# A change to a kernel

A Trainium2 kernel in raw Bass. Each change is traced through the code before it is run; then its result is given, and at the end why.

## The inputs

From the reference program:

~~~python
D_MODEL = 1024
BATCH = 1
SEQ = 256
DEPTH = 2
CHUNK = 64
Q_BLOCK = 128
HEAD_DIM = 64
FOX_HEADS = 12
FOX_WIDTH = FOX_HEADS * HEAD_DIM
DIFF_HEADS = 6
DIFF_QK_WIDTH = DIFF_HEADS * 2 * HEAD_DIM
DIFF_V_DIM = 2 * HEAD_DIM
DIFF_V_WIDTH = DIFF_HEADS * DIFF_V_DIM
MEM_HEADS = 4
MEM_WIDTH = MEM_HEADS * HEAD_DIM
MEM_TOKENS = 256
MIX_WIDTH = FOX_WIDTH + MEM_WIDTH
ROPE_THETA = 500000.0
ROT_DIM = HEAD_DIM // 4
D_FF = 256 * ((8 * D_MODEL // 3 + 255) // 256)
N_EXPERTS = 8
TOP_K = 2
EXPERT_FF = 7 * D_MODEL // 2
N_A = DEPTH // 2
N_B = DEPTH - N_A
N_DENSE = (DEPTH + 1) // 2
N_MOE = DEPTH // 2
EPS = 1e-5
MAX_START = 4096
kernel_name = "yoco_fox_diffattn_mem_moe_trunk"
_drawn_inputs = setup_inputs
def setup_inputs(seed: int = 0) -> dict:
    key = jax.random.key(seed)
    ks = jax.random.split(key, 26)
    f32 = jnp.float32
    def w(k, shape, fan_in):
        return jax.random.normal(k, shape, f32) * (fan_in ** -0.5)
    def gain(k, shape):
        return 1.0 + 0.02 * jax.random.normal(k, shape, f32)
    start = jax.random.randint(ks[2], (BATCH, 1), 0, MAX_START, dtype=jnp.int32)
    positions = start + jnp.arange(SEQ, dtype=jnp.int32)[None, :]
    a_cols = 3 * FOX_WIDTH + FOX_HEADS + MEM_WIDTH
    return {
        "x": jax.random.normal(ks[0], (BATCH, SEQ, D_MODEL), f32),
        "mem": jax.random.normal(ks[1], (BATCH, MEM_TOKENS, D_MODEL), f32),
        "positions": positions,
        "mix_norm_g": gain(ks[3], (DEPTH, D_MODEL)),
        "ffn_norm_g": gain(ks[4], (DEPTH, D_MODEL)),
        "mem_norm_g": gain(ks[5], (DEPTH, D_MODEL)),
        "w_mem_kv": w(ks[6], (DEPTH, D_MODEL, 2 * MEM_WIDTH), D_MODEL),
        "w_out": w(ks[7], (DEPTH, MIX_WIDTH, D_MODEL), MIX_WIDTH),
        "w_in_a": w(ks[8], (N_A, D_MODEL, a_cols), D_MODEL),
        "b_forget": 0.1 * jax.random.normal(ks[9], (N_A, FOX_HEADS), f32),
        "w_q_b": w(ks[10], (N_B, D_MODEL, DIFF_QK_WIDTH + MEM_WIDTH), D_MODEL),
        "lambda_q1": 0.1 * jax.random.normal(ks[11], (N_B, HEAD_DIM), f32),
        "lambda_k1": 0.1 * jax.random.normal(ks[12], (N_B, HEAD_DIM), f32),
        "lambda_q2": 0.1 * jax.random.normal(ks[13], (N_B, HEAD_DIM), f32),
        "lambda_k2": 0.1 * jax.random.normal(ks[14], (N_B, HEAD_DIM), f32),
        "subln_g": gain(ks[15], (N_B, DIFF_V_DIM)),
        "kv_norm_g": gain(ks[16], (D_MODEL,)),
        "w_kv_shared": w(ks[17], (D_MODEL, DIFF_QK_WIDTH + DIFF_V_WIDTH), D_MODEL),
        "w_gate_up_dense": w(ks[18], (N_DENSE, D_MODEL, 2 * D_FF), D_MODEL),
        "w_down_dense": w(ks[19], (N_DENSE, D_FF, D_MODEL), D_FF),
        "w_router": w(ks[20], (N_MOE, D_MODEL, N_EXPERTS), D_MODEL),
        "w_gate_up_moe": w(ks[21], (N_MOE, N_EXPERTS, D_MODEL, 2 * EXPERT_FF), D_MODEL),
        "w_down_moe": w(ks[22], (N_MOE, N_EXPERTS, EXPERT_FF, D_MODEL), EXPERT_FF),
        "final_norm_g": gain(ks[23], (D_MODEL,)),
    }
def setup_inputs(seed=0):
    import zlib
    import numpy as np
    out = dict(_drawn_inputs(seed))
    spreads = {}
    factors = {'mem_norm_g': 5.764,
     'subln_g': 18.918,
     'kv_norm_g': 2.936,
     'final_norm_g': 8.448,
     'ffn_norm_g': 3.191}
    for name, (base, spread) in spreads.items():
        noise = np.random.default_rng([zlib.crc32(name.encode()), seed]).standard_normal(out[name].shape)
        drawn = base * np.exp(spread * noise) if base else spread * noise
        out[name] = __import__('jax').numpy.asarray(drawn.astype(out[name].dtype))
    for name, factor in factors.items():
        out[name] = (out[name] * factor).astype(out[name].dtype)
    return out
~~~

## The kernel

This version passes the check below. Parts that the changes do not touch are left out, as marked.

~~~python
import math
from contextlib import ExitStack
import concourse.bass as bass
from concourse import mybir
import numpy as np
P = 128
F32, F32R, BF16 = mybir.dt.float32, mybir.dt.float32r, mybir.dt.bfloat16
I32, U32 = mybir.dt.int32, mybir.dt.uint32
ALU, ACT, AX = mybir.AluOpType, mybir.ActivationFunctionType, mybir.AxisListType
D, SEQ, MEM = 1024, 256, 256
KC = D // P
NT = SEQ // P
HD = 64
FOX_H, DIFF_H, MEM_H = 12, 6, 4
FOX_W, MEM_W = FOX_H * HD, MEM_H * HD
DV = 2 * HD
D_FF, N_EXP, E_FF = 2816, 8, 3584
ROT = 16
HALF = ROT // 2
# ... lines 20 to 24 left out
UNIT = 2048
RAW, SPLIT = 6, 3
AHEAD = 4
WIDE = 256
PROJ = ([("mk", 0), ("mv", 0), ("qm", 0)]
# ... lines 30 to 42 left out
EXTRAS = [U_MOE + MOE_UNITS * (N_EXP - 1) + pos for pos in (2, 8, 14, 20)]
# ... lines 44 to 54 left out
HEADS0 = [("mem", h) for h in range(MEM_H)] + [("fox", h) for h in range(FOX_H)]
# ... lines 56 to 65 left out
MEM_SPANS = ((0, 0, MEM), (1, MEM, 2 * MEM))
SELF_SPANS = ((1, 0, SEQ), (0, SEQ, SEQ + P))
def spans_of(kind):
    return MEM_SPANS if kind == "mem" else SELF_SPANS
# ... lines 70 to 131 left out
def build(nc, x, mem, positions, mix_norm_g, ffn_norm_g, mem_norm_g, w_mem_kv, w_out, w_in_a, b_forget, w_q_b,
          lambda_q1, lambda_k1, lambda_q2, lambda_k2, subln_g, kv_norm_g, w_kv_shared, w_gate_up_dense,
          w_down_dense, w_router, w_gate_up_moe, w_down_moe, final_norm_g, out):
    with ExitStack() as ctx:
        def sb(name, shape, dt=F32):
            return ctx.enter_context(nc.sbuf_tensor(name, shape, dt))
        def sem(name):
            return ctx.enter_context(nc.semaphore(name))
        raw = sb("raw", [P, RAW, UNIT])
        whi = sb("whi", [P, SPLIT, UNIT], F32R)
        wlo = sb("wlo", [P, SPLIT, UNIT], F32R)
        X = sb("X", [P, NT, D])
        hn = sb("hn", [P, NT, D])
        gain = sb("gain", [P, D])
        op_hi = [sb(f"op_hi{i}", [P, KC, SEQ], F32R) for i in range(2)]
        op_lo = [sb(f"op_lo{i}", [P, KC, SEQ], F32R) for i in range(2)]
        tok = sb("tok", [P, NT, D])
        attn = sb("attn", [P, len(EXTRAS) - 1, UNIT])
        def part(i, lo, hi, chunks):
            return attn[:, i, lo:hi].rearrange("p (c n) -> p c n", c=chunks)
        qT, kT, v = part(0, 0, 2 * FOX_W, 6), part(1, 0, 2 * FOX_W, 6), part(2, 0, 2 * FOX_W, NT)
        qmT = part(0, 2 * FOX_W, UNIT, 2)
        mkT = [sb("mkT0", [P, 2, MEM]), part(1, 2 * FOX_W, UNIT, 2)]
        mv = [sb("mv0", [P, 2, MEM_W]), part(2, 2 * FOX_W, UNIT, 2)]
        extra_slot = [attn[:, i, :] for i in range(len(EXTRAS) - 1)] + [tok[:].rearrange("p t d -> p (t d)")]
        gain_row = [gain[0:1, :], attn[0:1, 2, 0:D]]
        prob = [sb(f"prob{i}", [P, 512]) for i in range(AHEAD)]
# ... lines 159 to 162 left out
        gate_act, h2 = prob[0:2], probT[0:2]
        slot_oh = sb("slot_oh", [P, NT, P], F32R)
        slot_ohT = sb("slot_ohT", [P, SEQ], F32R)
        mix_gain = attn[:, 2, 0:D]
        small_T = prob[3][0:FOX_H, 0:SEQ]
        spare = [prob[0], prob[1], prob[2], probT[0]]
        y_last = prob[3]
        xT = [prob[1], prob[2], prob[3], probT[1]]
        spare6 = [prob[0], probT[0], prob[0], probT[0]]
        xg_hi, xg_lo = op_hi[1][:, :, 0:P], op_lo[1][:, :, 0:P]
        ye_hi, ye_lo = op_hi[1][:, :, P:2 * P], op_lo[1][:, :, P:2 * P]
        ident = sb("ident", [P, P])
        ident_bf = sb("ident_bf", [P, P], BF16)
        upper = sb("upper", [P, SEQ])
# ... lines 177 to 181 left out
        small_w = sb("small_w", [P, KC, FOX_H])
        small_hi = sb("small_hi", [P, KC, FOX_H], F32R)
        small_lo = sb("small_lo", [P, KC, FOX_H], F32R)
        router_w = sb("router_w", [P, KC, N_EXP])
        router_g = sb("router_g", [P, KC])
        b_f = sb("b_f", [P, FOX_H])
        subln = sb("subln", [P, DV])
        lam_v = attn[:, 1, 2 * FOX_W:2 * FOX_W + 4 * HD].rearrange("p (a n) -> p a n", a=4)
# ... lines 190 to 192 left out
        inv_f = sb("inv_f", [P, HALF])
        ang = sb("ang", [P, 3, NT, HALF])
        cosv = sb("cosv", [P, NT, HALF])
        sinv = sb("sinv", [P, NT, HALF])
        turn = sb("turn", [P, NT, HALF])
        rot = tok[:, :, FOX_W + DV:D].rearrange("p t (a h n) -> p a t h n", a=4, h=4)
        stat = sb("stat", [P, 8, 4, NT])
# ... lines 200 to 207 stand in the diff
        o_sq = tok[:, :, FOX_W:FOX_W + DV]
        o_ss = sb("o_ss", [P, 4, NT * DIFF_H])
        top = sb("top", [P, NT, 8])
        top_i = sb("top_i", [P, NT, 8], U32)
        top_f = sb("top_f", [P, NT, 8])
        gates = sb("gates", [P, NT, 4])
        oh = sb("oh", [P, 2, NT, N_EXP])
        comb = sb("comb", [P, NT, N_EXP])
        member = sb("member", [P, NT, N_EXP + 1])
        member_bf = sb("member_bf", [P, NT, N_EXP], BF16)
        rank = sb("rank", [P, NT, N_EXP + 1])
        iota8 = sb("iota8", [P, N_EXP])
        tok_f = sb("tok_f", [P, NT, 2])
        tok_id = sb("tok_id", [P, NT, 2], F32R)
# ... lines 222 to 227 stand in the diff
        known = sb("known", [P, 2, NT])
        share = sb("share", [P, 2, NT])
        back_of = sb("back_of", [P, 2, NT], I32)
        over = sb("over", [P, 2])
        over_i = sb("over_i", [P, 1], I32)
        bank = [ctx.enter_context(nc.psum_tensor(f"bank{i}", [P, 512], F32)) for i in range(8)]
# ... lines 234 to 247 left out
        consts = sem("consts")
        scale_ready, tok_ready = sem("scale_ready"), sem("tok_ready")
        router_in, router_ready = sem("router_in"), sem("router_ready")
        xT_act, xT_dve = sem("xT_act"), sem("xT_dve")
        ident_ready = sem("ident_ready")
        masks = sem("masks")
# ... lines 254 to 260 stand in the diff
        tr_ready = sem("tr_ready")
        fill_hi = sem("fill_hi")
        fill_lo = sem("fill_lo")
        proj_out = sem("proj_out")
        flT_ready, flT_out = sem("flT_ready"), sem("flT_out")
        fl_ready, fl_sum, fl_ln, logf_ready = sem("fl_ready"), sem("fl_sum"), sem("fl_ln"), sem("logf_ready")
        cum_ready, ncum_ready = sem("cum_ready"), sem("ncum_ready")
# ... lines 268 to 271 left out
        score_ready = sem("score_ready")
        rowmax = sem("rowmax")
        exp_done = sem("exp_done")
        prob_ready = sem("prob_ready")
        pT_ready = sem("pT_ready")
# ... lines 277 to 301 left out
        def rows(w):
            return w.rearrange("(k p) n -> p k n", p=P)
        mem_kv_v = [rows(w_mem_kv[i]) for i in range(2)]
        in_a_v, q_b_v, kv_v = rows(w_in_a[0]), rows(w_q_b[0]), rows(w_kv_shared)
        out_v = [rows(w_out[i]) for i in range(2)]
        gu_v, down_v = rows(w_gate_up_dense[0]), rows(w_down_dense[0])
        def proj_source(p):
# ... lines 309 to 313 left out
            if what in ("q", "k", "v"):
                c += FOX_W * "qkv".index(what)
                return in_a_v[:, :, c:c + WIDE]
            if what == "qm" and i == 0:
                return in_a_v[:, :, 3 * FOX_W + FOX_H:3 * FOX_W + FOX_H + MEM_W]
            if what == "qm":
                return q_b_v[:, :, FOX_W:FOX_W + MEM_W]
            if what == "rows":
# ... lines 322 to 343 left out
        def _(sp):
            def load(c, turns, src, shape):
# ... lines 346 to 354 left out
                sp.dma_start(dst, src).then_inc(landed, 16)
            for t in range(NT):
                sp.dma_start(tok[:, t, :], mem[0, P * t:P * (t + 1), :]).then_inc(mem_in[t], 16)
            for p in range(P_KV):
                load(unit_of(p), 0, proj_source(p), 2 if PROJ[p][0] == "rows" else KC)
                if p == 0:
                    sp.dma_start(X[:], x[0].rearrange("(t p) d -> p t d", p=P)).then_inc(x_in, 16)
            def ffn_load(kind, j, turns=0, moved=0):
                c = U_FFN + ffn_pos(kind, j)
                if kind == "D":
                    src = down_v[:, bass.ds(2 * (j + moved), 2), :]
# ... lines 366 to 378 left out
            def expert_loads(ps):
                def expert(e, extra=False):
# ... lines 381 to 384 left out
                    def go(kind, j):
                        for a in range(2):
                            c = base + moe_pos(kind, j, a)
                            if kind == "D":
                                src = dn_e[:, 4 * j + 2 * a:4 * j + 2 * a + 2, :]
                            else:
                                col = (E_FF if kind == "U" else 0) + 512 * j
                                src = gu_e[:, 4 * a:4 * a + 4, col:col + 512]
                            if extra == is_extra(c):
                                load(c, turns, src, 2 if kind == "D" else 4)
# ... lines 395 to 419 left out
        def _(pool):
            gains = [mem_norm_g[0], mix_norm_g[0], mem_norm_g[1], ffn_norm_g[0], kv_norm_g, mix_norm_g[1],
                     ffn_norm_g[1], final_norm_g]
            def load_gain(n, applied):
                pool.wait_ge(hn_ready, applied)
                g = gains[n].rearrange("(a d) -> a d", a=1)
                pool.dma_start(gain[:], g.to_broadcast([P, D])).then_inc(gain_in, 16)
            g = nc.gpsimd
            g.memset(ones_row, 1.0).then_inc(ones_ready, 1)
            g.memset(ident[:], 0.0).then_inc(masks, 1)
            g.memset(warm[:], 1.0).then_inc(masks, 1)
            pool.wait_ge(masks, 2)
            g.affine_select(out=ident[:], in_=ident[:], compare_op=ALU.not_equal, fill=1.0, base=0,
                            pattern=[[-1, P]], channel_multiplier=1).then_inc(ident_ready, 1)
            g.memset(upper[:], 1.0).then_inc(masks, 1)
            g.memset(ones_bf[:], 1.0).then_inc(masks, 1)
            g.memset(causal[:], 0.0).then_inc(masks, 1)
            g.memset(chunked[:], 0.0).then_inc(masks, 1)
            pool.wait_ge(masks, 6)
            g.affine_select(out=upper[:], in_=upper[:], compare_op=ALU.is_ge, fill=0.0, base=0,
                            pattern=[[1, SEQ]], channel_multiplier=-1).then_inc(masks, 1)
            g.affine_select(out=causal[:], in_=causal[:], compare_op=ALU.is_ge, fill=NEG, base=0,
                            pattern=[[-1, P]], channel_multiplier=1).then_inc(masks, 1)
            g.affine_select(out=chunked[:], in_=chunked[:], compare_op=ALU.is_ge, fill=NEG, base=-HD,
                            pattern=[[0, HD]], channel_multiplier=1).then_inc(masks, 1)
            pool.wait_ge(masks, 9)
            pool.wait_ge(ident_ready, 1)
            g.tensor_copy(ident_bf[:], ident[:]).then_inc(masks, 1)
            g.tensor_copy(upper_bf[:], upper[:, 0:P]).then_inc(masks, 1)
            g.iota(iota8[:], pattern=[[1, N_EXP]], base=0, channel_multiplier=0,
                   allow_small_or_imprecise_dtypes=True).then_inc(masks, 1)
            for i in range(HALF):
# ... lines 452 to 459 stand in the diff
                (b_f[:], b_forget[0:1, :].to_broadcast([P, FOX_H])),
                (subln[:], subln_g[0:1, :].to_broadcast([P, DV])),
                (pos_i[:], positions[0].rearrange("(t p) -> p t", p=P)),
            ] + [(lam_v[:, i, :], l[0:1, :].to_broadcast([P, HD]))
                 for i, l in enumerate((lambda_q1, lambda_k1, lambda_q2, lambda_k2))]
            assert len(smalls) == N_SMALL
            pool.wait_ge(raw_in[2], 16)
            pool.wait_ge(x_in, 16)
            with nc.allow_non_contiguous_dma("small columns"):
                for dst, src in smalls:
# ... lines 470 to 480 stand in the diff
                   allow_small_or_imprecise_dtypes=True).then_inc(slots_ready, 1)
            pool.wait_ge(pv_ready, N0)
            pool.dma_start(mix_gain, mix_norm_g[1:2, :].to_broadcast([P, D])).then_inc(mix_gain_in, 16)
            load_gain(4, 16)
            pool.wait_ge(mix_gain_in, 16)
            pool.wait_ge(gain_in, 16 * 2)
            for n, dst, g1 in ((4, hn, gain[:]), (5, tok, mix_gain)):
                for h in range(2):
                    cols = slice(512 * h, 512 * (h + 1))
                    pool.wait_ge(x_added, 3 + h)
                    g.tensor_tensor(dst[:, 1, cols], X[:, 1, cols], g1[:, cols], ALU.mult).then_inc(kv_gained, 1)
            pool.wait_ge(kv_gained, 4)
            load_gain(6, 22)
            pool.wait_ge(gain_in, 16 * 3)
            for t in range(NT):
                pool.wait_ge(x_out, 6 + 2 * t)
                g.tensor_tensor(hn[:, t, :], X[:, t, :], gain[:], ALU.mult).then_inc(hn_gained, 1)
            pool.wait_ge(hn_gained, NT)
            load_gain(7, 28)
# ... lines 500 to 518 left out
            for t in range(NT):
                pool.wait_ge(norm_ss, norm_count(7, t))
                g.tensor_tensor(hn[:, t, 512:D], X[:, t, 512:D], gain[:, 512:D], ALU.mult).then_inc(hn_gained, 1)
        @block.scalar
        def _(act):
            a = nc.scalar
            own = [0]
            def step(ins):
                own[0] += 1
                ins.then_inc(act_step, 1)
                act.wait_ge(act_step, own[0])
            def split_hi(c, turns=0):
                if is_extra(c):
                    src = extra_slot[EXTRAS.index(c)]
                    act.wait_ge(extra_in[EXTRAS.index(c)], 16)
                else:
                    r = ring(c)
                    src = raw[:, r % RAW, :]
# ... lines 537 to 539 left out
                a.copy(whi[:, c % SPLIT, :], src).then_inc(hi_ready, 1)
            def sqrt_table():
                a.activation(warm[:], warm[:], ACT.Sqrt)
            def square_piece(t, cols, i, dst=spare):
                return a.activation(dst[2 * t + i][:], X[:, t, cols], ACT.Square, accum_out=ss_part[:, t, i:i + 1])
# ... lines 545 to 547 left out
            def norm_squares(n, src, ready):
                if n:
                    act.wait_ge(tr_ready, 4 * n)
                for t in range(NT):
                    act.wait_ge(ready[min(t, len(ready) - 1)], 16)
                    a.activation(hn[:, t, :], src[:, t, :], ACT.Square,
                                 accum_out=stat[:, n, 0, t:t + 1]).then_inc(norm_ss, 1)
# ... lines 555 to 579 left out
            act.wait_ge(ident_ready, 1)
# ... lines 581 to 584 left out
            norm_squares(1, X, [x_in])
            split_until(3)
            norm_fill_hi(1)
            split_until(4)
            act.wait_ge(small_in, 16 * N_SMALL)
            a.copy(small_hi[:], small_w[:]).then_inc(small_hi_ready, 1)
# ... lines 591 to 603 stand in the diff
                act.wait_ge(pT_ready, s + 1)
                if s >= 2:
                    act.wait_ge(pv_ready, s - 1)
                a.copy(probT[s % 2][:, 0:w], bank[2][:, 0:w]).then_inc(pT_out, 1)
            def pair_hi0(pr):
                act.wait_ge(pv_ready, 2 * pr + 2)
                a.copy(op_hi[FILL_BUF[2]][:, pair_chunk(pr), :],
                       bank[3][:, 0:SEQ]).then_inc(fill_hi, 1)
# ... lines 612 to 616 left out
            step(a.activation(fg[:, 1], fg[:, 1], ACT.Exp))
            a.activation(fg[:, 1], fg[:, 1], ACT.Ln, bias=1.0).then_inc(fl_ln, 1)
            for s in range(N0 + 1):
# ... lines 620 to 628 left out
                if s == 10:
                    act.wait_ge(lam_ready, 1)
                    a.activation(lam[:, 2:4], lam[:, 0:2], ACT.Exp).then_inc(lam_exp, 1)
# ... lines 632 to 642 left out
            def exp1(g):
                act.wait_ge(rowmax, S1 + g + 1)
                act.wait_ge(pT_ready, R1 + (head_of(g - AHEAD) + 1 if g >= AHEAD else 0))
                pr, b = prob[g % AHEAD], bank[g % 2]
                for t, c0, c1 in spans_of(SETS1[g][0]):
                    ins = a.activation(pr[:, c0:c1], b[:, c0:c1], ACT.Exp, bias=negm[:, S1 + g, t:t + 1],
                                       accum_out=rsum[:, S1 + g, t:t + 1])
                ins.then_inc(exp_done, 1)
            def copy1(i):
                w = 512 if HEADS1[i][0] == "mem" else 384
                act.wait_ge(pT_ready, R1 + i + 1)
# ... lines 654 to 656 left out
            def mem_pair_hi(pr):
                act.wait_ge(pv_ready, R1 + 2 * pr + 2)
                a.copy(y1(op_hi, 6 + pr), bank[3][:, 0:SEQ]).then_inc(fill_hi, 1)
            def head_squares(h):
# ... lines 661 to 663 left out
                for t in range(NT):
                    i = 4 * (h // 2) + 2 * t + h % 2
                    ins = a.activation(o_sq[:, t, :], tok[:, t, DV * h:DV * (h + 1)], ACT.Square,
                                       accum_out=o_ss[:, 0, i:i + 1])
# ... lines 668 to 713 left out
            for n in (4, 5):
# ... lines 715 to 717 left out
                a.activation(dst[:, 1, :], dst[:, 1, :], ACT.Copy, scale=stat[:, 4, 3, 1:2]).then_inc(hn_ready, 2)
# ... lines 719 to 754 left out
            def scale_rows(t):
                act.wait_ge(hn_gained, t + 1)
                act.wait_ge(scale_ready, t + 1)
                a.activation(hn[:, t, :], hn[:, t, :], ACT.Copy, scale=stat[:, 6, 3, t:t + 1]).then_inc(hn_ready, 2)
            def gate_exps():
                act.wait_ge(top_ready, 1)
                a.activation(gates[:, :, 1], gates[:, :, 0], ACT.Exp).then_inc(gate_exp, 1)
# ... lines 762 to 772 left out
            def experts_act(ps):
# ... lines 774 to 796 left out
                def one_hot_T(e):
                    act.wait_ge(tb_ready, tb + turn * e + tb_count(ps, "oneT"))
                    a.copy(slot_ohT[:], bank[tb_bank(ps, "oneT")][:, 0:SEQ]).then_inc(ohT_out, 1)
# ... lines 800 to 870 left out
            for t in range(NT):
                act.wait_ge(last_scale, t + 1)
                act.wait_ge(hn_gained, NT + t + 1)
                a.activation(hn[:, t, 512:D], hn[:, t, 512:D], ACT.Copy,
                             scale=stat[:, 7, 3, t:t + 1]).then_inc(hn_done, 1)
        @block.vector
        def _(dve):
            d = nc.vector
            own = [0]
            def step(ins):
                own[0] += 1
                ins.then_inc(dve_step, 1)
                dve.wait_ge(dve_step, own[0])
            def split_lo(c, turns=0):
                dve.wait_ge(hi_ready, c + RAW * turns + 1)
                src = extra_slot[EXTRAS.index(c)] if is_extra(c) else raw[:, ring(c) % RAW, :]
                d.tensor_tensor(wlo[:, c % SPLIT, :], src, whi[:, c % SPLIT, :].bitcast(F32),
                                ALU.subtract).then_inc(lo_ready, 1)
# ... lines 889 to 892 left out
            def norm_mean(n, t, parts=0):
# ... lines 894 to 896 left out
                d.tensor_scalar(stat[:, n, 1, t:t + 1], stat[:, n, 0, t:t + 1], 1.0 / D, EPS, ALU.mult,
                                ALU.add).then_inc(norm_var, 1)
# ... lines 899 to 924 left out
            def sum_norm(n, banks, ready, counts, done):
                for q in range(4):
# ... lines 927 to 930 left out
                    d.tensor_tensor(X[:, t, cols], X[:, t, cols], bank[banks + q][:], ALU.add).then_inc(done, 1)
# ... lines 932 to 938 left out
            def norm_fill_lo(n, parts=range(4)):
                f = NORM_FILL[n]
                hi, lo = op_hi[FILL_BUF[f]], op_lo[FILL_BUF[f]]
                for g in parts:
                    t, h = g // 2, g % 2
                    dve.wait_ge(fill_hi, int(FILL[f]) - 3 + g)
                    d.tensor_tensor(lo[:, 4 * h:4 * h + 4, t * P:(t + 1) * P],
                                    bank[g][:].rearrange("p (c n) -> p c n", c=4),
                                    hi[:, 4 * h:4 * h + 4, t * P:(t + 1) * P].bitcast(F32),
                                    ALU.subtract).then_inc(fill_lo, 1)
# ... lines 949 to 973 left out
            norm_dve(1, X)
# ... lines 975 to 980 left out
            d.tensor_tensor(small_lo[:], small_w[:], small_hi[:].bitcast(F32), ALU.subtract).then_inc(small_lo_ready, 1)
            split_until(5)
            def lambda_dots():
# ... lines 984 to 986 left out
                d.tensor_reduce(lam[:, 0:2], lam4[:, :, 0, :], AX.X, ALU.add).then_inc(lam_ready, 1)
                d.tensor_scalar(subln[:], subln[:], 1.0 - LAM_INIT, None, ALU.mult)
            def forget_sums():
                dve.wait_ge(fl_ready, 1)
                for t in range(NT):
                    ins = d.tensor_tensor(fg[:, 0, t, :], bank[7][:, FOX_H * t:FOX_H * (t + 1)], b_f[:], ALU.add)
# ... lines 993 to 995 left out
            def forget_logs():
                dve.wait_ge(fl_ln, 1)
                dve.wait_ge(fl_sum, 1)
                d.scalar_tensor_tensor(out=fg[:, 2], in0=fg[:, 0], scalar=0.0, in1=fg[:, 1], op0=ALU.min,
                                       op1=ALU.subtract).then_inc(logf_ready, 1)
            def lambda_value():
                dve.wait_ge(lam_exp, 1)
                step(d.tensor_tensor(lam[:, 4:5], lam[:, 3:4], lam[:, 2:3], ALU.subtract))
                step(d.tensor_scalar(lam[:, 5:6], lam[:, 4:5], LAM_INIT, None, ALU.subtract))
# ... lines 1005 to 1012 left out
            def angles(w):
                two_pi = 2 * math.pi
                c1 = 6.28125
                c2 = float(np.float32(np.float64(two_pi - c1) * 2 ** 20 // 1 / 2 ** 20))
                c3 = float(np.float32(two_pi - c1 - c2))
                magic = float(3 * 2 ** 22)
                step(d.tensor_scalar(turn[:], ang[:, 0], 1.0 / two_pi, 0.25 * (w - 1), ALU.mult, ALU.add))
                step(d.tensor_scalar(turn[:], turn[:], magic, None, ALU.add))
                step(d.tensor_scalar(turn[:], turn[:], magic, None, ALU.subtract))
                prev = ang[:, 0]
                for c in (c1, c2, c3):
                    step(d.scalar_tensor_tensor(out=ang[:, w], in0=turn[:], scalar=-c, in1=prev, op0=ALU.mult,
                                                op1=ALU.add))
                    prev = ang[:, w]
                if w == 2:
                    step(d.tensor_scalar(ang[:, w], ang[:, w], math.pi / 2, None, ALU.add))
                ins = d.tensor_scalar(ang[:, w], ang[:, w], 3.1415925, -3.1415925, ALU.min, ALU.max)
                if w == 2:
# ... lines 1031 to 1048 stand in the diff
                step(d.reciprocal(rinv[:, s, :], rsum[:, s, :]))
                pr = prob[s % 3]
                for t, c0, c1 in spans_of(HEADS0[s][0]):
                    ins = d.tensor_scalar(pr[:, c0:c1], pr[:, c0:c1], rinv[:, s, t:t + 1], None, ALU.mult)
                ins.then_inc(prob_ready, 1)
            def pair_lo0(pr):
                c = pair_chunk(pr)
                dve.wait_ge(fill_hi, int(FILL[1]) + pr + 1)
                d.tensor_tensor(op_lo[FILL_BUF[2]][:, c, :], bank[3][:, 0:SEQ],
                                op_hi[FILL_BUF[2]][:, c, :].bitcast(F32), ALU.subtract).then_inc(fill_lo, 1)
# ... lines 1059 to 1074 stand in the diff
            split_until(7)
            normalise0(0)
            take(P_A)
            for s in range(N0 + 1):
                for u in ended_in(s):
                    if PROJ[u][0] != "rows":
# ... lines 1081 to 1106 left out
                if s == 11:
                    lambda_value()
                    dve.wait_ge(router_in, 32)
                    d.tensor_tensor(router_w[:], router_w[:], router_g[:].unsqueeze(2).to_broadcast([P, KC, N_EXP]),
# ... lines 1111 to 1119 left out
            def max1(g):
                dve.wait_ge(score_ready, S1 + g + 1)
                b = bank[g % 2]
                for t, c0, c1 in spans_of(SETS1[g][0]):
                    ins = d.tensor_reduce(negm[:, S1 + g, t:t + 1], b[:, c0:c1], AX.X, ALU.max, negate=True)
                ins.then_inc(rowmax, 1)
            def normalise1(i):
                kind, _ = HEADS1[i]
# ... lines 1128 to 1130 left out
                if kind == "diff":
                    step(d.reciprocal(rinv[:, g - 1:g + 1, :], rsum[:, g - 1:g + 1, :]))
                    p1, p2 = prob[(s - 1) % AHEAD], prob[s % AHEAD]
                    d.tensor_scalar(rinv[:, g, :], rinv[:, g, :], neg_lam, None, ALU.mult)
                    for t, c0, c1 in SELF_SPANS:
                        ins = d.tensor_scalar(p1[:, c0:c1], p1[:, c0:c1], rinv[:, g - 1, t:t + 1], None, ALU.mult)
# ... lines 1137 to 1149 left out
            def applied_dve(i):
                kind, h = HEADS1[i]
                if kind == "diff":
                    dve.wait_ge(pv_ready, R1 + i + 1)
                    d.tensor_copy(o4[:, :, h, :],
                                  bank[3][:, 0:SEQ].rearrange("p (t n) -> p t n", t=NT)).then_inc(o_out, 1)
                elif h % 2:
                    c = 6 + h // 2
                    dve.wait_ge(fill_hi, int(FILL[5]) + h // 2 + 1)
                    d.tensor_tensor(y1(op_lo, c), bank[3][:, 0:SEQ], y1(op_hi, c).bitcast(F32),
                                    ALU.subtract).then_inc(fill_lo, 1)
            def head_var(pr):
                dve.wait_ge(o_squared, 2 * pr + 2)
                d.tensor_scalar(o_ss[:, 1, 4 * pr:4 * pr + 4], o_ss[:, 0, 4 * pr:4 * pr + 4], 1.0 / DV, EPS, ALU.mult,
                                ALU.add).then_inc(o_var, 1)
# ... lines 1165 to 1174 left out
            def head_pair_lo(pr):
                dve.wait_ge(fill_hi, int(FILL[5]) + 3 + pr)
                d.tensor_tensor(op_lo[KV_BUF][:, 2 * pr:2 * pr + 2, :],
                                bank[OT_BANK[pr]][:].rearrange("p (c n) -> p c n", c=2),
                                op_hi[KV_BUF][:, 2 * pr:2 * pr + 2, :].bitcast(F32), ALU.subtract).then_inc(fill_lo, 1)
            def tile_fill_lo(n, t):
                hi, lo = op_hi[FILL_BUF1[n - 4]], op_lo[FILL_BUF1[n - 4]]
                for h in range(2):
                    dve.wait_ge(fill_hi, int(FILL[4]) + 4 * t + 2 * (n - 4) + h + 1)
                    d.tensor_tensor(lo[:, 4 * h:4 * h + 4, t * P:(t + 1) * P],
                                    bank[TR_BANK1[n - 4][t] + h][:].rearrange("p (c n) -> p c n", c=4),
                                    hi[:, 4 * h:4 * h + 4, t * P:(t + 1) * P].bitcast(F32),
                                    ALU.subtract).then_inc(fill_lo, 1)
            def add_tile(q):
                t, cols = q // 2, slice(512 * (q % 2), 512 * (q % 2 + 1))
                dve.wait_ge(*[(acc_ready, 4), (acc_ready, 5), (acc_ready, 6), (unit_used, U_KV)][q])
                d.tensor_tensor(X[:, t, cols], X[:, t, cols], bank[q][:], ALU.add).then_inc(x_added, 1)
            def rotate(p, count):
# ... lines 1193 to 1202 left out
                d.tensor_tensor(x2, rot[:, 2], rot[:, 3], ALU.add).then_inc(rot_ready, 1)
# ... lines 1204 to 1220 left out
            def ffn_h2_lo(j, moved=0):
                dve.wait_ge(h2_hi, j + 1 + moved)
                d.tensor_tensor(h2T_lo[j % 2][:], h2[j % 2][:], h2T_hi[j % 2][:].bitcast(F32),
                                ALU.subtract).then_inc(h2_lo, 1)
# ... lines 1225 to 1307 left out
            def add_rows(q):
                t, cols = q // 2, slice(512 * (q % 2), 512 * (q % 2 + 1))
                dve.wait_ge(*[(acc_ready, 7), (acc_ready, 8), (acc_ready, 9), (unit_used, U_MOE)][q])
                d.tensor_tensor(X[:, t, cols], X[:, t, cols], bank[4 + q][:], ALU.add).then_inc(x_out, 1)
# ... lines 1312 to 1338 left out
            d.tensor_tensor(member_bf[:], oh[:, 0], oh[:, 1], ALU.add).then_inc(member_ready, 1)
# ... lines 1340 to 1386 left out
            def experts_dve(ps):
# ... lines 1388 to 1399 left out
                def halves(use, count, hi, lo, ready, done):
                    for i in range(2):
                        dve.wait_ge(ready, count + i + 1)
                        b = bank[tb_bank(ps, f"gather{i}")] if use == "gather" else bank[i]
                        d.tensor_tensor(lo[:, 4 * i:4 * i + 4, :], b[:].rearrange("p (c n) -> p c n", c=4),
                                        hi[:, 4 * i:4 * i + 4, :].bitcast(F32), ALU.subtract).then_inc(done, 1)
                def output_lo(e):
                    halves("output", 2 * (yb + e) - 2, ye_hi, ye_lo, ye_hi_ready, ye_lo_ready)
                def add_back(e, i):
# ... lines 1409 to 1413 left out
                    d.scalar_tensor_tensor(out=X[:, t, cols], in0=bank[tb_bank(ps, f"back{i}")][:],
                                           scalar=comb[:, t, bass.ds(e - 1, 1)], in1=X[:, t, cols],
                                           op0=ALU.mult, op1=ALU.add).then_inc(x_added, 1)
                def add_stored(i, t):
                    dve.wait_ge(back_in, 16 * NT * (i + 1))
                    dve.wait_ge(x_added, 4 + NT * i)
                    d.scalar_tensor_tensor(out=X[:, t, :], in0=hn[:, t, :], scalar=share[:, i, t:t + 1],
                                           in1=X[:, t, :], op0=ALU.mult, op1=ALU.add).then_inc(x_added, 1)
                def expert(e, turns, first=False, final=False):
# ... lines 1423 to 1426 left out
                    def evac_T(j):
                        dve.wait_ge(h2_hi, hb + MOE_STEPS * e + j + 1)
                        d.tensor_tensor(h2T_lo[j % 2][:], bank[tb_bank(ps, f"T{j}")][:], h2T_hi[j % 2][:].bitcast(F32),
                                        ALU.subtract).then_inc(h2_lo, 1)
# ... lines 1431 to 1511 left out
            def close():
                dve.wait_ge(ye_hi_ready, 1)
                d.tensor_tensor(ye_lo[:, 0:4, :], bank[0][:].rearrange("p (c n) -> p c n", c=4),
                                ye_hi[:, 0:4, :].bitcast(F32), ALU.subtract).then_inc(ye_lo_ready, 1)
# ... lines 1516 to 1534 left out
        def _(pe):
# ... lines 1536 to 1571 left out
            def project(p, parts=(0, 1)):
                what, _ = PROJ[p]
# ... lines 1574 to 1601 left out
            def out_rows(p, parts=(0, 1), between=None):
                _, i = PROJ[p]
# ... lines 1604 to 1634 left out
            def small_product(dst, f, lo_col, hi_col):
                hi, lo = op_hi[FILL_BUF[f]], op_lo[FILL_BUF[f]]
                return product(dst[0:hi_col - lo_col, 0:SEQ],
                               [((small_hi[:, k, lo_col:hi_col], small_lo[:, k, lo_col:hi_col]),
                                 (hi[:, k, :], lo[:, k, :])) for k in range(KC)])
            def small_transposes(dst, n):
                for t in range(NT):
                    last = m.transpose(dst[:, n * t:n * (t + 1)], small_T[0:n, P * t:P * (t + 1)], ident[0:n, 0:n])
                return last
            def mem_scores(c, mk):
                for t in range(NT):
                    for i in range(2):
# ... lines 1647 to 1649 left out
                        if t == NT - 1:
                            mm.then_inc(score_ready, 1)
            def self_scores(c):
                for t, c0, c1 in SELF_SPANS:
                    for i in range(2):
                        rows_i = slice(HD * i, HD * (i + 1))
                        m.matmul(bank[i][:, c0:c1], qT[rows_i, c, P * t:P * (t + 1)], kT[rows_i, c, 0:c1 - c0],
# ... lines 1657 to 1669 stand in the diff
                if kind == "mem":
# ... lines 1671 to 1678 stand in the diff
            def transposes0(s):
                kind, _ = HEADS0[s]
                pe.wait_ge(prob_ready, s + 1)
                if s:
                    pe.wait_ge(pT_out, s)
                for i in range(4 if kind == "mem" else 3):
                    j = block_of(kind, i)
                    tr = m.transpose(bank[2][:, P * j:P * (j + 1)], prob[s % 3][:, P * i:P * (i + 1)], ident[:])
                tr.then_inc(pT_ready, 1)
            def values0_pair(s):
                kind, h = HEADS0[s]
                pr = s // 2
                pe.wait_ge(pT_out, s + 2)
                if kind == "fox" and h % 4 == 0:
# ... lines 1693 to 1696 left out
                val = v if kind == "fox" else mv[0]
                for k in range(2):
                    for i in range(2):
                        rows_i = slice(HD * i, HD * (i + 1))
                        cols = slice(HD * (h + i), HD * (h + i + 1))
                        q0 = P if kind == "fox" and k == 1 else 0
                        mm = m.matmul(b[rows_i, q0:SEQ], val[:, k, cols], probT[i][:, SEQ * k:SEQ * k + SEQ - q0],
# ... lines 1704 to 1706 left out
            def score1_pair(g):
# ... lines 1708 to 1715 left out
                if kind == "mem":
                    return mem_scores(c, mkT[1])
                self_scores(c)
                for i in range(2):
                    m.matmul(bank[i][:, P:SEQ + P].rearrange("p (t n) -> p t n", t=NT)[:, :, HD:P], ident_bf[:],
                             chunked[:].unsqueeze(1).to_broadcast([P, NT, HD]), start=False,
                             stop=True).then_inc(score_ready, 1)
            def transposes1(i):
                kind, _ = HEADS1[i]
# ... lines 1725 to 1729 left out
                src = prob[(last_set(i) - (kind == "diff")) % AHEAD]
                for c in range(4 if kind == "mem" else 3):
                    j = block_of(kind, c)
                    tr = m.transpose(bank[2][:, P * j:P * (j + 1)], src[:, P * c:P * (c + 1)], ident[:])
                tr.then_inc(pT_ready, 1)
# ... lines 1735 to 1765 left out
            def heads_T(j):
                src = head_cols(PROJ.index((("kd", "qd")[j % 2], j // 2)))
# ... lines 1768 to 1770 left out
                head_transposes(bank[7], lambda t, c: src[:, t, P * c:P * (c + 1)]).then_inc(qk_tr, 1)
# ... lines 1772 to 1777 left out
            def tile_transposes(n, t):
                src = (hn, tok)[n - 4]
# ... lines 1780 to 1786 left out
            def forget_cum():
# ... lines 1788 to 1791 left out
                m.matmul(b[0:FOX_H, SEQ + P:2 * SEQ], fg[:, 2, 1, :], upper[:, 0:P], start=False,
                         stop=True).then_inc(cum_ready, 1)
# ... lines 1794 to 1800 left out
            pe.wait_ge(ident_ready, 1)
# ... lines 1802 to 1809 left out
            small_product(bank[7], 1, 0, FOX_H).then_inc(flT_ready, 1)
# ... lines 1811 to 1813 left out
            small_transposes(bank[7], FOX_H).then_inc(fl_ready, 1)
# ... lines 1815 to 2152 left out
~~~

## The check

Each version is built for the chip and then run in the instruction-level simulator with its race detector on. The run must end, and the outputs must be finite and agree with the reference within bounds. A version can fail by a data race, a semaphore race, a deadlock, NaN or inf, wrong values, a read of memory that it has not written, or a refusal by the build. The simulator fills memory that was never written with NaN and refuses most reads of bytes that still belong to an earlier tile.

## Change 1, to the kernel above

~~~diff
--- before.py
+++ after.py
@@ -200,8 +200,8 @@
         ss_part = sb("ss_part", [P, NT, 4])
         warm = sb("warm", [P, 1])
         fg = sb("fg", [P, 3, NT, FOX_H])
-        ncum = sb("ncum", [P, SEQ + P], F32R)
-        pick = sb("pick", [P, FOX_H], F32R)
+        ncum = sb("ncum", [FOX_H, SEQ])
+        decay = [prob[3][:].rearrange("p (i n) -> p i n", i=2), part(2, 2 * FOX_W, UNIT, 2)]
         negm = sb("negm", [P, 32, NT])
         rsum = sb("rsum", [P, 32, NT])
         rinv = sb("rinv", [P, 32, NT])
@@ -222,6 +222,7 @@
         row_of = sb("row_of", [P, 1], I32)
         hn_rows = nc.dram_tensor("hn_rows", (SEQ, D), F32).ap()
         xg_rows, ye_rows = hn[:, 0, :], hn[:, 1, :]
+        cum_rows = nc.dram_tensor("cum_rows", (FOX_H, SEQ), F32).ap()
         y_rows = nc.dram_tensor("y_rows", ((N_EXP - 1) * P, D), F32).ap()
         place = sb("place", [P, 2, NT, N_EXP])
         slot_of = sb("slot_of", [P, 2, NT])
@@ -254,7 +255,7 @@
         small_hi_ready, small_lo_ready = sem("small_hi_ready"), sem("small_lo_ready")
         norm_ss, norm_var, norm_std = sem("norm_ss"), sem("norm_var"), sem("norm_std")
         o_var, o_std = sem("o_var"), sem("o_std")
-        pick_ready = sem("pick_ready")
+        cum_out, decay_in = sem("cum_out"), sem("decay_in")
         acc_ready = sem("acc_ready")
         x_out = sem("x_out")
         hn_ready = sem("hn_ready")
@@ -452,8 +453,7 @@
                 f = float(np.float32(THETA) ** np.float32(-(np.float32(i) * np.float32(2.0) / np.float32(ROT))))
                 g.memset(inv_f[:, i:i + 1], f).then_inc(masks, 1)
             g.memset(member[:, :, N_EXP:N_EXP + 1], 0.0).then_inc(masks, 1)
-            g.memset(ncum[:].bitcast(F32), 0.0).then_inc(masks, 1)
-            pool.wait_ge(masks, 14 + HALF)
+            pool.wait_ge(masks, 13 + HALF)
             g.memset(rank[:, :, N_EXP:N_EXP + 1], 0.0).then_inc(consts, 1)
             smalls = [
                 (small_w[:], in_a_v[:, :, 3 * FOX_W:3 * FOX_W + FOX_H]),
@@ -470,11 +470,22 @@
                     pool.dma_start(dst, src).then_inc(small_in, 16)
             pool.wait_ge(gain_out, 2)
             pool.dma_start(gain[:], mem_norm_g[1:2, :].to_broadcast([P, D])).then_inc(mem_gain_in, 16)
-            load_gain(3, 12)
+            def load_decay(pr):
+                if pr >= 2:
+                    pool.wait_ge(rowmax, MEM_H + 2 * pr - 2)
+                pool.dma_start(decay[pr % 2], cum_rows[2 * pr:2 * pr + 2, :].rearrange("(a i) n -> a i n", a=1)
+                               .to_broadcast([P, 2, SEQ])).then_inc(decay_in, 16)
+            pool.wait_ge(ncum_ready, 1)
+            pool.dma_start(cum_rows, ncum[:]).then_inc(cum_out, 16)
+            pool.wait_ge(cum_out, 16)
+            load_decay(0)
+            load_decay(1)
             with nc.allow_non_contiguous_dma("small columns"):
                 pool.dma_start(router_w[:], rows(w_router[0])).then_inc(router_in, 16)
                 pool.dma_start(router_g[:], ffn_norm_g[1].rearrange("(k p) -> p k", p=P)).then_inc(router_in, 16)
-            pool.wait_ge(cum_ready, 1)
+            for pr in range(2, FOX_H // 2):
+                load_decay(pr)
+            load_gain(3, 12)
             g.iota(slot_no[:], pattern=[[1, SEQ]], base=1, channel_multiplier=0,
                    allow_small_or_imprecise_dtypes=True).then_inc(slots_ready, 1)
             g.iota(tok_f[:], pattern=[[P, NT], [0, 2]], base=0, channel_multiplier=1,
@@ -591,13 +602,15 @@
             a.activation(warm[:], warm[:], ACT.Exp)
             split_until(5)
             def exp0(s):
+                kind, _ = HEADS0[s]
                 act.wait_ge(rowmax, s + 1)
-                if s >= 3:
+                if kind == "mem" and s >= 3:
                     act.wait_ge(pT_ready, s - 2)
-                pr, b = prob[s % 3], bank[s % 2]
-                for t, c0, c1 in spans_of(HEADS0[s][0]):
-                    ins = a.activation(pr[:, c0:c1], b[:, c0:c1], ACT.Exp, bias=negm[:, s, t:t + 1],
-                                       accum_out=rsum[:, s, t:t + 1])
+                pr = prob[s % 3]
+                src = bank[s % 2] if kind == "mem" else pr
+                for t, c0, c1 in spans_of(kind):
+                    ins = a.activation(pr[:, c0:c1], src[:, c0:c1], ACT.Exp, bias=negm[:, s, t:t + 1],
+                                       scale=1.0 if kind == "mem" else -1.0, accum_out=rsum[:, s, t:t + 1])
                 ins.then_inc(exp_done, 1)
             def copy0(s):
                 w = 512 if HEADS0[s][0] == "mem" else 384
@@ -1031,18 +1044,26 @@
                     ins.then_inc(ang_ready, 1)
                 else:
                     step(ins)
-            dve.wait_ge(ident_ready, 1)
-            d.tensor_tensor(pick[:], ident[:, 0:FOX_H], ident[:, 32:32 + FOX_H], ALU.add).then_inc(pick_ready, 1)
             take(1)
             take(P_QM)
             split_until(6)
             dve.wait_ge(flT_ready, 1)
             d.tensor_copy(small_T, bank[7][0:FOX_H, 0:SEQ]).then_inc(flT_out, 1)
             def max0(s):
-                dve.wait_ge(score_ready, s + 1)
+                kind, h = HEADS0[s]
                 b = bank[s % 2]
-                for t, c0, c1 in spans_of(HEADS0[s][0]):
-                    ins = d.tensor_reduce(negm[:, s, t:t + 1], b[:, c0:c1], AX.X, ALU.max, negate=True)
+                if kind == "mem":
+                    dve.wait_ge(score_ready, s + 1)
+                    for t, c0, c1 in MEM_SPANS:
+                        ins = d.tensor_reduce(negm[:, s, t:t + 1], b[:, c0:c1], AX.X, ALU.max, negate=True)
+                else:
+                    dve.wait_ge(decay_in, 16 * (h // 2 + 1))
+                    dve.wait_ge(pT_ready, s - 2)
+                    dve.wait_ge(score_ready, s + 1)
+                    rows = decay[h // 2 % 2]
+                    for t, c0, c1 in SELF_SPANS:
+                        ins = d.tensor_tensor_reduce(prob[s % 3][:, c0:c1], b[:, c0:c1], rows[:, h % 2, 0:c1 - c0],
+                                                     -1.0, 3.0e38, ALU.add, ALU.min, negm[:, s, t:t + 1])
                 ins.then_inc(rowmax, 1)
             def normalise0(s):
                 dve.wait_ge(exp_done, s + 1)
@@ -1059,16 +1080,7 @@
             def decay_rows():
                 dve.wait_ge(cum_ready, 1)
                 dve.wait_ge(consts, 1)
-                cum = bank[7][0:FOX_H, SEQ:2 * SEQ]
-                spans = ((cum, 0, SEQ), (cum[:, 0:P], SEQ, SEQ + P))
-                for src, c0, c1 in spans:
-                    ins = d.tensor_scalar(ncum[0:FOX_H, c0:c1], src, -1.0, None, ALU.mult)
-                step(ins)
-                for src, c0, c1 in spans:
-                    ins = d.scalar_tensor_tensor(out=ncum[32:32 + FOX_H, c0:c1], in0=src, scalar=-1.0,
-                                                 in1=ncum[0:FOX_H, c0:c1].bitcast(F32), op0=ALU.mult,
-                                                 op1=ALU.subtract)
-                ins.then_inc(ncum_ready, 1)
+                d.tensor_scalar(ncum[:], bank[7][0:FOX_H, SEQ:2 * SEQ], -1.0, None, ALU.mult).then_inc(ncum_ready, 1)
             max0(0)
             max0(1)
             forget_sums()
@@ -1657,13 +1669,12 @@
                                  start=c0 == 0, stop=False)
             def score0_pair(s):
                 kind, h = HEADS0[s]
-                if s >= 2:
+                if s > MEM_H:
+                    pe.wait_ge(rowmax, s)
+                elif s:
                     pe.wait_ge(exp_done, s)
                 if s == 0:
                     pe.wait_ge(proj_out, takes(P_QM))
-                if kind == "fox" and h == 0:
-                    pe.wait_ge(ncum_ready, 1)
-                    pe.wait_ge(pick_ready, 1)
                 if kind == "fox" and h % 4 == 0:
                     pe.wait_ge(proj_out, takes(P_A + 3 * (h // 4) + 1))
                 c = h // 2
@@ -1671,8 +1682,6 @@
                     return mem_scores(c, mkT[0])
                 self_scores(c)
                 for i in range(2):
-                    m.matmul(bank[i][:, 0:SEQ + P], pick[:, h + i:h + i + 1].to_broadcast([P, P]), ncum[:],
-                             start=False, stop=False)
                     m.matmul(bank[i][:, P:SEQ + P].rearrange("p (t n) -> p t n", t=NT), ident_bf[:],
                              causal[:].unsqueeze(1).to_broadcast([P, NT, P]), start=False,
                              stop=True).then_inc(score_ready, 1)
~~~

### Trace

1. The hunks in order.
- Allocations: `ncum` shrinks to [12, 256] fp32 and `pick` goes. `decay` is two [P, 2, 256] views, of `prob[3]` and of `attn[:, 2, 1536:2048]`.
- `cum_rows`, a (12, 256) DRAM tensor, is added.
- Semaphores `cum_out` and `decay_in` replace `pick_ready`.
- Pool setup: the `ncum` memset goes and the `masks` threshold drops to 13 + HALF.
- Pool: `ncum` is stored to DRAM and six broadcast loads follow. `load_gain(3, 12)` moves later and the `cum_ready` wait goes.
- `exp0`: fox heads read `prob` in place with scale -1.
- `max0`: fox heads use `tensor_tensor_reduce`.
- `decay_rows` becomes one negation.
- `score0_pair`: different waits and no `pick` matmul.

2. Masks count. Memsets of ident and warm give 2, four more memsets give 6, three selects give 9, two copies and an iota give 12, HALF memsets give 20, and `member` gives 21. The new wait is 13 + 8 = 21, so it agrees.

3. Arithmetic. `ncum` holds -cum, and `rows` broadcasts it over the partitions (the queries), with key positions along each row. With the scale applied to the sum, `prob` gets -(b + rows), and the minimum from seed 3.0e38 is -max. `exp0` computes exp(-1·prob + negm) = exp(logit - max). Spans (1, 0, 256) and (0, 256, 384) take `rows[..., 0:256]` and `0:128`, which are the right keys. The causal matmul still closes columns 128:384 and increments `score_ready`, so values hold.

4. Operands. `max0` reads one PSUM operand and one SBUF operand and writes SBUF fp32, all legal for VectorE. Pool's DMAs touch SBUF and DRAM only. The broadcast repeats the source, not the destination.

5. Is `prob[3]` free when `load_decay(0)` writes it? Its earlier tenant is `small_T`, written by DVE and read by `small_transposes`, which signals `fl_ready`. DVE waits `fl_ready` in `forget_sums` and later signals `ncum_ready` in `decay_rows`. Pool waits `ncum_ready` and then `cum_out` at 16. The store is therefore complete before the loads read `cum_rows`, and `small_T` is finished with.

6. Is `attn[:, 2, 1536:2048]`, also `mv[1]`, written while decay lives there? `pair_lo0` waits `FILL[1] + pr + 1`, so the head outputs are the fill directly after fill 1. `hn_ready` at 12 covers norms 0 to 2, with layer 1's memory norm as the third. The `NORM_FILL` line is left out. No printed line puts `mv[1]`'s evacuation among the fox heads, so no fault can be shown here.

7. Reuse of the decay slots. `load_decay(2)` waits `rowmax` at 4 + 4 - 2 = 6, meaning s = 4 and s = 5 (heads 0 and 1) have read slot 0. `load_decay(3)` waits 8, after heads 2 and 3 on slot 1. `load_decay(5)` waits 12. The write-after-read side closes.

8. Reuse of `prob[s % 3]`. `max0(4)` writes `prob[1]` after `pT_ready` at 2, so `transposes0(1)` is done. `max0(10)` waits 8 and `max0(15)` waits 13; the same holds. `exp0(s)` waits `rowmax` at s + 1 before reading in place.

9. Banks 0 and 1. `score0_pair(4)` takes the `elif` branch and waits `exp_done` at 4, since memory heads still read PSUM from ACT. `score0_pair(6)` waits `rowmax` at 6, and fox reads finish in `max0(5)`. No bank is overwritten early.

10. Cycles. `score0_pair(s)` previously needed `exp0(s - 1)`, itself waiting `pT_ready` at s - 3. `max0(s - 1)` now waits that same count. `decay_rows` must precede `max0(4)` on DVE, because the old scores 4 and 5 already needed `ncum_ready`. The router loads sit before `load_decay(2)`, and DVE's `router_in` wait comes at s = 11, so no circle appears there. Lines 1081 to 1106, with the exact interleaving, are left out.

11. The removed `cum_ready` wait. Pool now waits `ncum_ready`, signalled after DVE waited `cum_ready`, so the later iotas remain ordered after the cumulative matmul. `load_gain(3, 12)` keeps its `hn_ready` guard and is still the first load counted in `gain_in`.

12. The data wait for `decay`. The lines are `load_decay(0)`, `load_decay(1)`, each with `.then_inc(decay_in, 16)`, and `dve.wait_ge(decay_in, 16 * (h // 2 + 1))`. Pool issues the first two back to back, with no wait between them when pr < 2. Head 0 waits for 16. Can increments of load 1 meet that wait? The Trainium skill's DMA page says that a DMA's 16 is sixteen separate +1s from engines finishing independently, and that two in-flight DMAs sharing a semaphore can satisfy a wait meant for the first. Fifteen from load 0 plus one from load 1 make 16, with one engine's share of `prob[3]` not landed. Issue order on the Pool queue does not close this.

13. Later trips. Head 2 waits 32. `load_decay(2)` starts once `rowmax` reaches 6, which rests only on `decay_in` at 16, so load 1 may still be in flight while load 2 counts toward 32. The fault recurs for slot 1. By contrast `mem_in[t]` gives each in-flight load its own semaphore, while `small_in` and `router_in` are waited only at their totals.

14. Weighing. Arithmetic, slot reuse, PSUM reuse and the counts close. The standing fault is `decay_in`, shared by unordered DMAs with a wait at an intermediate total; it exists on every schedule as a wait that different increments can meet, first at `max0(4)`. A data race on `prob[3]` is its consequence. The forecast is a semaphore race, with some doubt whether the checker treats loads of one Pool queue as ordered.

Verdict before the run: it fails with a semaphore race (chance of passing: 24 in 100).

### Result

The version failed with a semaphore race.

~~~text
SemaphoreRace: DVE (I-3488) waits for semaphore $143 decay_in >= 16, which can be met by Pool (I-1297) (incremented it to 16) and also by Pool (I-1298) (incremented it to 32): on hardware the wait may pass after either.
~~~

## Trying a fix

Step 12 found it, and step 13 its later trips: DVE (I-3488) is head 0's wait for `decay_in >= 16`; Pool (I-1297) and (I-1298) are `load_decay(0)` and `load_decay(1)`. Each of the two slots needs its own semaphore and count.

~~~diff
--- before.py
+++ after.py
@@ -256,5 +256,5 @@
         norm_ss, norm_var, norm_std = sem("norm_ss"), sem("norm_var"), sem("norm_std")
         o_var, o_std = sem("o_var"), sem("o_std")
-        cum_out, decay_in = sem("cum_out"), sem("decay_in")
+        cum_out, decay_in = sem("cum_out"), [sem(f"decay_in{i}") for i in range(2)]
         acc_ready = sem("acc_ready")
         x_out = sem("x_out")
@@ -475,5 +475,5 @@
                     pool.wait_ge(rowmax, MEM_H + 2 * pr - 2)
                 pool.dma_start(decay[pr % 2], cum_rows[2 * pr:2 * pr + 2, :].rearrange("(a i) n -> a i n", a=1)
-                               .to_broadcast([P, 2, SEQ])).then_inc(decay_in, 16)
+                               .to_broadcast([P, 2, SEQ])).then_inc(decay_in[pr % 2], 16)
             pool.wait_ge(ncum_ready, 1)
             pool.dma_start(cum_rows, ncum[:]).then_inc(cum_out, 16)
@@ -1058,5 +1058,5 @@
                         ins = d.tensor_reduce(negm[:, s, t:t + 1], b[:, c0:c1], AX.X, ALU.max, negate=True)
                 else:
-                    dve.wait_ge(decay_in, 16 * (h // 2 + 1))
+                    dve.wait_ge(decay_in[h // 2 % 2], 16 * (h // 4 + 1))
                     dve.wait_ge(pT_ready, s - 2)
                     dve.wait_ge(score_ready, s + 1)
~~~

Loads 0, 2 and 4 now count 16, 32 and 48 on one semaphore, loads 1, 3 and 5 on the other. Load 2 waits `rowmax` at 6, so it follows both waits for load 0; later loads follow likewise. One semaphore is added. The remaining risk is a fault the first one hid, perhaps over `mv[1]`'s bytes or in the left-out interleaving of `max0`. Steps 7 to 10 make a pass likelier than not. Chance of passing: 80 in 100.

The patched version passed the check.

The pass confirms that one semaphore per slot closes the race, and it bears out the hope for `mv[1]` and the interleaving; the patched version was not run on a chip. It cures the fault: loads 0 and 1 still overlap, every part of the change stays, and one semaphore more is used. "Each of the two slots needs its own semaphore" says too much: one semaphore would also serve if Pool waited for each load's full count before it issued the next, but then loads 0 and 1 would not overlap. "I-3488 is head 0's wait" reads more than the message gives: heads 0 and 1 both wait for 16.

## Why change 1 failed

The deciding rule is in the Trainium skill's DMA page: a DMA's 16 is made of separate increments from engines that finish independently, so two DMAs in flight on one semaphore can meet a wait meant for the first. The issue order of one queue does not help.

Before the change no DMA carried the decay rows: VectorE wrote `ncum` on chip and TensorE waited for `ncum_ready`.

By that page a chip could read stale rows too; not run.

The trace in hindsight. Step 12 decided it, and the run bears it out. Step 13's count for `load_decay(2)` holds: 4 + 4 - 2 = 6, while heads 0 and 1 both wait only for 16.

The result settles step 14's doubt: the checker does not treat the completions of two loads of one Pool queue as ordered. The message reports no data race, which step 14 calls the consequence; the patched version shows none.

Step 6 rested on left-out lines about `mv[1]`, and step 10 on a left-out interleaving. Step 5's `decay_rows`, which can only come after the printed `forget_sums()`, is also called in left-out lines. The pass shows no fault at any of the three.

To carry over. When a change prefetches into two slots with DMAs that share one semaphore, check whether any wait sits at an intermediate total while a later load is ordered neither after that wait nor after the increments that the wait counts; slot-reuse waits that start only at the third load do not order the first two.
